# A change to a kernel

A Trainium2 kernel in raw Bass. Each change is traced through the code before it is run; then its result is given, and at the end why.

## The inputs

From the reference program:

~~~python
D_MODEL = 1024
BATCH = 1
SEQ = 256
DEPTH = 4
N_MIXERS = 3
N_A_LAYERS = (DEPTH + 2) // 3
N_B_LAYERS = (DEPTH + 1) // 3
N_C_LAYERS = DEPTH // 3
RMS_EPS = 1e-6
CONV_W = 3
NA_HEAD_DIM = 64
NA_HEADS = D_MODEL // NA_HEAD_DIM
GRID_W = 64
NA_MAX_ROWS = 8
NA_COLS = 16
NA_QCOLS = 16
NA_SPAN = NA_QCOLS + NA_COLS
HYENA_ORDER = 2
HYENA_BANDS = 16
HYENA_EMB = 1 + 2 * HYENA_BANDS
HYENA_FILTER_HIDDEN = 64
HYENA_DECAY_TARGET = 1e-2
HYENA_FAST_DECAY = 0.3
HYENA_SLOW_DECAY = 1.5
FFN_HIDDEN = ((8 * D_MODEL + 3 * 256 - 1) // (3 * 256)) * 256
DEPTH_2 = 1
N_META = 16
CHUNK = 128
META_PAD = (-N_META) % CHUNK
RET_HEADS = 8
RET_DK = 64
RET_DV = 128
RET_QK_W = RET_HEADS * RET_DK
RET_V_W = RET_HEADS * RET_DV
MLA_HEADS = 8
MLA_Q_RANK = 384
MLA_KV_RANK = 256
MLA_NOPE = 64
MLA_ROPE = 32
MLA_DV = 64
MLA_QK = MLA_NOPE + MLA_ROPE
D_FF = ((-(-8 * D_MODEL // 3) + 255) // 256) * 256
ROPE_BASE = 10000.0
GN_EPS = 1e-5
D_IN = int(sum(SPLIT_SIZES))
def setup_inputs(seed=0):
    out = dict(first_inputs(seed))
    for name, value in second_inputs(seed + 1).items():
        if name != "x":
            out[name + "_2"] = value
    return out
def setup_inputs(seed=0):
    import zlib
    import numpy as np
    out = dict(_drawn_inputs(seed))
    spreads = {}
    factors = {'b_q_norm_g': 8.0,
     'b_k_norm_g': 8.0,
     'b_rpb': 8.0,
     'c_short_b': 7.004,
     'c_f_b1': 8.0,
     'c_f_b2': 8.0,
     'c_f_freq': 8.0,
     'norm_mix_w_2': 8.0,
     'ret_gn_w_2': 8.0,
     'mla_q_norm_w_2': 8.0,
     'mla_kv_norm_w_2': 8.0,
     'norm_ffn_w_2': 7.53}
    for name, (base, spread) in spreads.items():
        noise = np.random.default_rng([zlib.crc32(name.encode()), seed]).standard_normal(out[name].shape)
        drawn = base * np.exp(spread * noise) if base else spread * noise
        out[name] = __import__('jax').numpy.asarray(drawn.astype(out[name].dtype))
    for name, factor in factors.items():
        out[name] = (out[name] * factor).astype(out[name].dtype)
    return out
~~~

## The kernel

This version passes the check below. Parts that the changes do not touch are left out, as marked.

~~~python
import math
from contextlib import ExitStack
import numpy as np
import concourse.bass as bass
from concourse import mybir
F32 = mybir.dt.float32
F32R = mybir.dt.float32r
ALU = mybir.AluOpType
ACT = mybir.ActivationFunctionType
AXX = mybir.AxisListType.X
P = 128
D = 1024
C = D // P
SEQ, META = 256, 16
L = SEQ + META
# ... lines 16 to 33 left out
def _vec_layout():
    at = 0
    for name, n in (("mix_g", DEPTH * C), ("ffn_g", DEPTH * C), ("a_conv", 2 * 3 * C), ("c_conv", 3 * 24),
                    ("c_bias", 24), ("c_skip", 2 * C), ("mix_w2", C), ("ffn_w2", C), ("final_w", C), ("gn_w", C),
# ... lines 38 to 42 left out
NVEC = _vec_layout()
# ... lines 44 to 50 left out
NCON = _con_layout()
# ... lines 52 to 56 left out
class Phase:
    def __init__(self, name, panels, k, panel0, tile0, bank0, tiles, block0):
        self.name, self.n, self.k, self.p0, self.t0, self.b0 = name, panels, k, panel0, tile0, bank0
# ... lines 60 to 87 left out
YR = {"in0": 0, "in3": C, "mrg": 2 * C}
# ... lines 89 to 93 left out
class Chain:
    def __init__(self, eng, sem):
        self.eng, self.sem, self.n = eng, sem, 0
    def __call__(self, ins):
        self.n = self.n + 1
        ins.then_inc(self.sem, 1)
        self.eng.wait_ge(self.sem, self.n)
def build(nc, a, out):
    ctx = ExitStack()
    def sem(name):
        return ctx.enter_context(nc.semaphore(name))
# ... lines 105 to 115 left out
    x = sb("x", [P, C, L])
    hyx = overlay("hyx", [("ab", [P, 2, 2, HC], F32), ("ut", [P, 2, HC], F32), ("am", [P, 2, HC], F32)])
    mlx = overlay("mlx", [("s", [P, 3, 2, L], F32), ("pt", [P, 2, 3, SEQ], F32)])
    xh = sb("xh", [P, C, L], F32R)
    xl = sb("xl", [P, C, L], F32R)
    vec = sb("vec", [P, NVEC])
    con = sb("con", [P, NCON])
# ... lines 123 to 135 left out
    start = overlay("start", [("conv", [P, 40 * 256], F32), ("filt_in", [EMB, SEQ + P], F32),
                              ("filt_w2", [FHID, P], F32), ("filt_x", [P, SEQ], F32)])
    filt_in, filt_w2, filt_x = start["filt_in"], start["filt_w2"], start["filt_x"]
    ffn = overlay("ffn", [("hh", [P, FC, L], F32R), ("hl", [P, FC, L], F32R)])
    Y = [("yh", [P, C, L], F32R), ("yl", [P, C, L], F32R)]
    cm = overlay("conv", Y + [("c", [P, C, SEQ], F32), ("cv", [P, C, SEQ], F32), ("cu", [P, 2, SEQ + 2], F32)])
# ... lines 142 to 156 left out
    RETY = [("retyh", [P, C, L], F32R), ("retyl", [P, C, L], F32R)]
# ... lines 158 to 164 left out
        return t[:].rearrange("p a b -> p (a b)")[:, 0:MH * MDV]
    mla_vt = [flat(silu), flat(square), flat(gate)]
    latent_sq = [silu[:, 0, :], silu[:, 1, :], square[:, 0, :], square[:, 1, :], gate[:, 0, :]]
    latent_rr = [sumsq, root]
    uv = [rt["t"][:, 4 * i:4 * i + 2, :].rearrange("p a b -> p (a b)")[:, 0:MH * MDV] for i in range(2)]
    ml = overlay("mla", ML0 + [("c", [P, 6, L], F32), ("kr", [P, 2, L], F32),
                               ("q", [P, 2, SEQ], F32), ("pad", [P, 8 * L - 2 * SEQ], F32),
                               ("res", [P, C, SEQ], F32), ("qraw", [P, SEQ], F32), ("k", [P, 2, L], F32),
                               ("mx", [P, 3, 2], F32), ("sm", [P, 3, 2], F32), ("rs", [P, 3, 2], F32),
                               ("pad2", [P, RH * SEQ - SEQ - 2 * L - 18], F32), ("g", [P, 16, SEQ], F32),
                               ("uq", [P, 3, MH * MQK], F32), ("uk", [P, 2, MH * NOPE], F32),
                               ("pad3", [P, SEQ + RH * RW + 6 * SEQ + 3 * D - 16 * SEQ - 3 * MH * MQK - 2 * MH * NOPE],
                                F32), ("tab", [P, NMTAB], F32)]) | mlx
    def filter_parts(n):
        return [hy["H"][:, 1, 2 * p:2 * p + 2, :] if n == 0 else hy["ab"][:, p] for p in range(2)]
    def magnitudes(n):
        return hy["frY"][:, 0:2, :] if n == 0 else hy["am"][:]
    def spectrum_bank(n, i):
        return bank[(0, 1, 2, 0, 2)[i] + (0 if n else 4)]
    def back_bank(u, j):
        return bank[j + (4 if u == 3 else 0)]
    def sum_bank(n):
        return bank[3 if n else 7]
    pair = gate[:].rearrange("p a b -> p (a b)")[:, 0:HC]
    middle = square[:].rearrange("p a b -> p (a b)")[0:1, 0:HC]
    mg = overlay("mrg", ML0 + [("yh2", [P, C, L], F32R), ("yl2", [P, C, L], F32R), ("r", [P, C, SEQ], F32)])
    def v(name, m=0):
        return vec[:, bass.ds(VEC[name] + m, 1)]
    def k_(name, n, rows=P):
        return con[0:rows, CON[name]:CON[name] + n]
    ident, ones = k_("ident", P), k_("ones", P)
    A = slice(META, L)
    B = slice(0, L)
    Q = slice(0, SEQ)
    def roped_cols(i):
        return A if i < 4 else B
    def latent_cols(g):
# ... lines 202 to 207 stand in the diff
    x_hi, x_lo = sem("x_hi"), sem("x_lo")
    norm_total, root_ready, rinv_ready = sem("norm_total"), sem("root_ready"), sem("rinv_ready")
    squared, sum_added = sem("squared"), sem("sum_added")
    gate_silu, hid_ready, hid_hi, hid_lo = sem("gate_silu"), sem("hid_ready"), sem("hid_hi"), sem("hid_lo")
    y_ready, y_hi, y_lo = sem("y_ready"), sem("y_hi"), sem("y_lo")
    dve_chain, act_chain, pool_chain = sem("dve_chain"), sem("act_chain"), sem("pool_chain")
    eps_set = sem("eps_set")
    filt_ps, filt_arg, filt_sin = sem("filt_ps"), sem("filt_arg"), sem("filt_sin")
    bias_loaded, bias_masked = sem("bias_loaded"), sem("bias_masked")
    na = {s: sem(f"na_{s}") for s in ("loaded", "squared", "sums", "k_root", "k_inv", "spread", "k_ready", "q_root",
                                      "q_ready", "vps", "vt", "scores", "biased", "exp", "p", "turned", "pt", "out")}
    hs = {s: sem(f"hy_{s}") for s in ("tables", "filter_in", "ws", "F", "ab", "abs", "am", "norm", "inv", "Hps", "even",
                                      "middle", "wings", "H", "turned", "ut", "U", "Y", "back", "z")}
    re = {s: sem(f"ret_{s}") for s in ("loaded", "tab", "lg", "e", "E", "silu", "rot", "roped", "vps", "vt", "scores",
                                       "sd", "yps", "squared", "yc", "vps2", "var", "rr")}
    ms = {s: sem(f"mla_{s}") for s in ("loaded", "tab", "uv", "squared", "sums", "ln", "mean", "rr", "normed", "krot", "kr", "vps", "vt",
                                       "qps", "qraw", "rot", "q", "kps", "k", "scores", "max", "exp", "p",
                                       "turned", "pt", "out")}
    gate_on = sem("gate_on")
    first_squares = sem("first_squares")
    conv_in, first_tap = sem("conv_in"), sem("first_tap")
    out_ready, stored = sem("out_ready"), sem("stored")
    SUMS = C + 1
    block = ctx.enter_context(nc.Block())
    ATT_V = [(PH["in1"].b0 + 16) % 4, (PH["in1"].b0 + 17) % 4]
    ATT_O = [(PH["in1"].b0 + 18) % 4, (PH["in1"].b0 + 19) % 4]
    GATE = PH["in_gate"]
    RET_Y = [bank[(GATE.b0 + 2) % 4], bank[(GATE.b0 + 3) % 4]]
    def gate_place(j):
        if j == 15:
            return 5, GATE.t0 + j + 4
        return (GATE.b0 + j % 2) % 4, GATE.t0 + j + (1 if j < 2 else 3)
    def unit_heads(u):
        return [4 * (u // 2) + u % 2 + 2 * i for i in range(2)]
    def by_column(ap):
        return ap.rearrange("p (c r) -> p r c", r=GRID_ROWS)
    def by_row(ap):
        return ap.rearrange("p (r c) -> p r c", r=GRID_ROWS)
    def tiles_out(ph):
# ... lines 247 to 258 stand in the diff
                p = ph.p0 + first + j + 4 * i
                slot = (ph.p0 + first + j) % RING
                if ph.p0 + first >= RING:
                    sp.wait_ge(panel_lo, p - RING + 1)
                sp.dma_start(raw[:, slot, 0:width], src[ph.block0 + first + j + 4 * i]).then_inc(loaded[slot], 16)
            if n >= 8:
                with sp.Fori(0, n // 4) as i:
                    for j in range(4):
                        one(i, j)
                for j in range(n % 4):
                    one(n // 4, j)
            else:
                for j in range(n):
                    one(0, j)
        def filter_inputs(n):
            half, order = n % 2, n // 2
            for r in range(2):
                sp.dma_start(hy["w3"][FHID * r:FHID * r + FHID, :, :],
                             a["filt_w3"][:, 2 * order:2 * order + 2, half * HC:(half + 1) * HC])\
                    .then_inc(hs["filter_in"], 16)
            sp.dma_start(hy["decay"][:], a["decay"][:, :, half * HC:(half + 1) * HC])\
                .then_inc(hs["filter_in"], 16)
# ... lines 281 to 287 stand in the diff
                sp.dma_start(at["tab"][:], a["att_tab"]).then_inc(na["loaded"], 16)
                for q in range(4):
                    panels(ph, 8 + 4 * q, 4)
                    sp.dma_start(at["bias"][:, 2 * q:2 * q + 2], a["bias"][:, 2 * q:2 * q + 2]).then_inc(bias_loaded, 16)
                panels(ph, 24, ph.n - 24)
            elif name == "in2":
                panels(ph, 0, 8)
                sp.wait_ge(panel_used, ph.p0)
                sp.dma_start(hy["fdft"][:], a["fdft"]).then_inc(hs["tables"], 16)
                sp.dma_start(hy["idft"][:], a["idft"]).then_inc(hs["tables"], 16)
                sp.dma_start(hy["hdft"][:], a["hdft"]).then_inc(hs["tables"], 16)
                filter_inputs(0)
                panels(ph, 8, 16)
            elif name == "out2":
                for n in range(1, 4):
                    if n == 2:
                        panels(ph, 0, 4)
                    sp.wait_ge(hs["ab"], 2 * n)
                    sp.wait_ge(hs["ws"], n)
                    filter_inputs(n)
                panels(ph, 4, 4)
            elif name == f"down{DEPTH - 1}":
                sp.wait_ge(panel_used, PH[f"up{DEPTH - 1}"].p0)
                sp.dma_start(rx["rel"][:], a["ret_rel"]).then_inc(re["loaded"], 16)
                sp.dma_start(rx["dec"][:], a["decays"].broadcast_to([P, 2, RH])).then_inc(re["loaded"], 16)
                sp.dma_start(rt["tab"][:], a["ret_tab"]).then_inc(re["tab"], 16)
                panels(ph, 0, ph.n)
            elif name == "in_gate":
                panels(ph, 0, 4)
                sp.wait_ge(re["vps"], 8)
                sp.wait_ge(re["roped"], 8)
                sp.dma_start(ml["tab"][:], a["mla_tab"]).then_inc(ms["tab"], 16)
                panels(ph, 4, 4)
                panels(ph, 8, 3)
                sp.wait_ge(re["scores"], 2)
                for i in range(2):
                    sp.dma_start(uv[i], a["uv"][:, i, :]).then_inc(ms["uv"], 16)
                panels(ph, 11, 5)
                sp.wait_ge(re["yps"], RH)
                sp.wait_ge(re["sd"], RH)
                sp.dma_start(ml["uq"][:], a["uq"]).then_inc(ms["loaded"], 16)
                sp.dma_start(ml["uk"][:], a["uk"]).then_inc(ms["loaded"], 16)
            else:
                panels(ph, 0, ph.n)
        for m in range(C):
            sp.wait_ge(out_ready, m + 1)
            sp.dma_start(out[:, m, :], x[:, m, A]).then_inc(stored, 16)
        sp.wait_ge(stored, 16 * C)
    @block.tensor
    def _(pe):
        def panel(ph, i, j, hi, lo, cols, ready, place=None):
# ... lines 339 to 357 left out
                        pe.wait_ge(ready[0], ready[1] + k + 1)
                    wc = slice(w * P, (w + 1) * P)
                    first = k == 0
                    last = k == (FC - 1 if ph.k == K11 else len(ks) - 1)
                    pe.matmul(ps, whi[:, slot, wc], hi[:, k, cols], start=first, stop=False)
                    pe.matmul(ps, whi[:, slot, wc], lo[:, k, cols], start=False, stop=False)
                    mm = pe.matmul(ps, wlo[:, slot, wc], hi[:, k, cols], start=False, stop=last)
                    w += 1
            mm.then_inc(panel_used, 1)
        def first_panels(ph, hi, lo, cols, ready, norm, norm_cols):
            for j in range(2):
                pe.wait_ge(panel_lo, ph.p0 + j + 1)
                pe.wait_ge(bank_free, ph.t0 + j + 1)
            for k in range(K8):
                if k == 4 and norm:
                    total(norm, norm_cols)
                pe.wait_ge(ready[0], ready[1] + k + 1)
                for j in range(2):
                    slot = (ph.p0 + j) % RING
                    ps = bank[(ph.b0 + j) % 4][:, 0:cols.stop - cols.start]
                    wc = slice(k * P, (k + 1) * P)
                    pe.matmul(ps, whi[:, slot, wc], hi[:, k, cols], start=k == 0, stop=False)
                    pe.matmul(ps, whi[:, slot, wc], lo[:, k, cols], start=False, stop=False)
                    mm = pe.matmul(ps, wlo[:, slot, wc], hi[:, k, cols], start=False, stop=k == K8 - 1)
                    if k == K8 - 1:
                        mm.then_inc(panel_used, 1)
        def total(norm, cols):
            if norm:
                pe.wait_ge(sum_added, SUMS * norm)
                mm = pe.matmul(bank[7][:, cols], ones, sumsq[:, cols], start=True, stop=True)
            else:
                pe.wait_ge(first_squares, 1)
                for k in range(C):
                    mm = pe.matmul(bank[7][:, cols], ones, cm["cv"][:, k, :], start=k == 0, stop=k == C - 1)
            mm.then_inc(norm_total, 1)
        def product(name, hi, lo, cols, ready, norm=None):
            ph = PH[name]
# ... lines 395 to 402 stand in the diff
                    for j in range(4):
                        panel(ph, i, j, hi, lo, cols, ready)
            else:
                for i in range(first, rounds):
                    for j in range(4):
                        panel(ph, i, j, hi, lo, cols, ready)
            for j in range(ph.n % 4):
                panel(ph, rounds, j, hi, lo, cols, None)
        def filter_layer(layer):
            if layer == 0:
                pe.wait_ge(filt_loaded, 32)
                w, y = filt_in[:, SEQ:SEQ + P], filt_in[:, 0:SEQ]
            else:
                pe.wait_ge(filt_sin, 1)
                w, y = filt_w2[:], filt_hid[0:FHID, :]
            pe.matmul(bank[6][:, 0:SEQ], w, y, start=True, stop=True).then_inc(filt_ps, 1)
        def attention(norm):
            ph = PH["in1"]
            def tab(name, at0, n, rows=P):
                return at["tab"][0:rows, ATAB[name] + at0:ATAB[name] + at0 + n]
            def head_sums(m):
                pe.wait_ge(na["squared"], m + 1)
                if m < 8:
                    pe.matmul(bank[4][0:NH, 0:SEQ], tab("kind", NH * m, NH), at["sq"][:, m % 4, :], start=m == 0,
                              stop=m == 7).then_inc(na["sums"], 1)
                else:
                    for r in range(2):
                        mm = pe.matmul(bank[5][:, NH * r + 2 * (m - 8):NH * r + 2 * (m - 8) + 2],
                                       at["sq"][:, m % 4, r * P:(r + 1) * P], tab("pair", 0, 2), start=True, stop=True)
                    mm.then_inc(na["sums"], 1)
            def spread(m):
                if m == 0:
                    pe.wait_ge(na["k_inv"], 1)
                if m >= 4:
                    pe.wait_ge(na["k_ready"], 2 * (m // 2) - 2)
                pe.matmul(bank[6 + m // 2 % 2][:, SEQ * (m % 2):SEQ * (m % 2) + SEQ], tab("spread", P * m, P, NH),
                          at["kr"][:], start=True, stop=True).then_inc(na["spread"], 1)
# ... lines 440 to 486 left out
            first_panels(ph, xh, xl, A, (x_lo, C * norm), norm, A)
# ... lines 488 to 509 left out
        def hyena(norm):
# ... lines 511 to 550 left out
            def out_slices(ks):
                po = PH["out2"]
                for k in ks:
                    pe.wait_ge(y_lo, YBASE["in2"] + k + 1)
                    for j in range(3):
# ... lines 556 to 563 left out
                        mm = pe.matmul(ps, wlo[:, slot, wc], hy["yh"][:, k, A], start=False, stop=k == C - 1)
                        if k == C - 1:
                            mm.then_inc(panel_used, 1)
            ph = PH["in2"]
            first_panels(ph, xh, xl, A, (x_lo, C * norm), norm, A)
# ... lines 569 to 614 left out
            out_slices(range(HJ, C))
            for j in range(3, 8):
                panel(PH["out2"], j // 4, j % 4, hy["yh"], hy["yl"], A, None)
        def retention_in(norm):
            ph = PH["in_ret"]
            first_panels(ph, xh, xl, A, (x_lo, C * norm), norm, B)
# ... lines 621 to 703 left out
        def latent():
# ... lines 705 to 721 left out
            for t in range(MH + 4):
# ... lines 723 to 732 left out
                if 2 <= t < 10:
                    if t == 2:
                        pe.wait_ge(y_lo, YBASE["ret"] + C)
# ... lines 736 to 739 left out
                    if h:
                        pe.wait_ge(ms["q"], h)
                    pe.matmul(bank[1][0:MQK, Q], rot, ml["qraw"][0:MQK, :], start=True,
                              stop=True).then_inc(ms["rot"], 1)
                    for i in range(2):
                        mm = pe.matmul(bank[0][0:NOPE, B], ml["uk"][:, i, h * NOPE:(h + 1) * NOPE],
                                       latents[:, 3 + i, :], start=i == 0, stop=i == 1)
                    mm.then_inc(ms["kps"], 1)
                h = t - 4
                if 0 <= h < MH:
                    pe.wait_ge(ms["pt"], h + 1)
                    if h >= 2 and h % 2 == 0:
                        pe.wait_ge(y_lo, YBASE["mla"] + h // 2)
                    rows = slice(MDV * (h % 2), MDV * (h % 2) + MDV)
                    for r, (t0, tn) in enumerate(JT):
                        mm = pe.matmul(bank[2][rows, Q], mla_vt[r][0:tn, h * MDV:(h + 1) * MDV],
                                       ml["pt"][0:tn, h % 2, r, :], start=r == 0, stop=r == 2)
                    mm.then_inc(ms["out"], 1)
                h = t - 1
                if 0 <= h < MH:
                    pe.wait_ge(ms["q"], h + 1)
                    pe.wait_ge(ms["k"], h + 1)
                    if h:
                        pe.wait_ge(ms["exp"], h)
                    for r, (t0, tn) in enumerate(QT):
                        mm = pe.matmul(bank[3 + r][0:tn, B], ml["q"][0:MQK, h % 2, t0:t0 + tn],
                                       ml["k"][0:MQK, h % 2, :], start=True, stop=True)
                    mm.then_inc(ms["scores"], 1)
                h = t - 3
                if 0 <= h < MH:
                    pe.wait_ge(ms["p"], h + 1)
                    if h:
                        pe.wait_ge(ms["pt"], h)
                    for r, (t0, tn) in enumerate(JT):
                        for q, (q0, qn) in enumerate(QT):
                            o = q0 + (SEQ if r == 2 else 0)
                            mm = pe.transpose(bank[6 + r % 2][0:tn, o:o + qn], ml["s"][0:qn, h % 3, q, t0:t0 + tn],
# ... lines 777 to 785 stand in the diff
                attention(norm)
            elif kind == "hyena":
                hyena(norm)
            else:
                product(f"in{layer}", xh, xl, A, (x_lo, C * norm), norm)
            if layer == 0:
                filter_layer(1)
            norm += 1
            bufs = {"conv": cm, "attention": at, "hyena": hy}[kind]
            if kind != "hyena":
                product(f"out{layer}", bufs["yh"], bufs["yl"], A, (y_lo, YBASE[f"in{layer}"]))
            product(f"up{layer}", xh, xl, A, (x_lo, C * norm), norm)
            norm += 1
            product(f"down{layer}", ffn["hh"], ffn["hl"], A, (hid_lo, FC * layer))
        retention_in(norm)
        norm += 1
        retention()
        latent()
        product("mla_out", ml["yh"], ml["yl"], A, None)
        product("w_o", mg["yh2"], mg["yl2"], A, (y_lo, YBASE["mrg"]))
        product("up4", xh, xl, A, (x_lo, C * norm), norm)
        norm += 1
        product("down4", ffn["hh"], ffn["hl"], A, (hid_lo, FC * DEPTH))
        total(norm, A)
        assert norm + 1 == NORMS
    def steps(eng, ph, first, n, step, chain=None, per=0, ahead=4, loop=True):
        crossing = first + n == ph.n and ph.next_k != ph.k
        rounds = n // 4 - (1 if crossing else 0)
        def one(i, j, split):
            step(i, j, split)
        if rounds > 1 and loop:
            start = chain.n if chain else 0
            with eng.Fori(0, rounds) as i:
                if chain:
                    chain.n = start + i * per
                for j in range(4):
                    one(i, j, ph.k)
# ... lines 823 to 834 left out
    def _(act):
# ... lines 836 to 847 left out
        def only_split(ph, first=0, n=None):
# ... lines 849 to 851 left out
        def residual_split(ph, gain, norm, cols):
            half = ph.k == K11
            def step(i, j, k):
                m = j // 2 + 2 * i if half else j + 4 * i
                if not half or j % 2:
# ... lines 857 to 860 left out
                    nc.scalar.activation(square[:, (j // 2 if half else j) % 2, cols], x[:, m, cols],
                                         ACT.Square).then_inc(squared, 1)
                split_hi(ph, 0, i, j, k)
            steps(act, ph, 0, ph.n, step, loop=gain is not None)
        def conv_tap(name, m):
            base = VEC["c_conv"] if name == "in2" else VEC["a_conv"] + (int(name[2:]) // 3) * 3 * C
            return vec[:, bass.ds(base + m, 1)]
        def first_taps(ph, first, n):
            def step(i, j, k):
# ... lines 870 to 874 left out
                else:
                    act.wait_ge(conv_in, TAPS[ph.name] - (24 if ph.name == "in3" else 0) + j + 1 + 4 * i)
                    src, dst, bias = cm["cu"][:, j % 2, 0:SEQ], cm["cv"][:, m, :], 0.0
# ... lines 878 to 901 left out
        def attention():
            ph = PH["in1"]
            def square(m):
# ... lines 905 to 907 left out
                nc.scalar.activation(at["sq"][:, m % 4, :], at["qkv"][:, m, :], ACT.Square,
# ... lines 909 to 1002 left out
        def retention():
            act.wait_ge(bank_free, tiles_out(PH["in_ret"]))
            act.wait_ge(re["E"], RH)
            for i in range(8):
# ... lines 1007 to 1013 left out
                if 2 <= i < 7:
                    c, cols = i - 2, latent_cols(0 if i - 2 < QR // P else 1)
                    act.wait_ge(bank_free, PH["in_mla"].t0 + c + 5)
                    nc.scalar.activation(latent_sq[c][:, cols], latents[:, c, A if c < QR // P else B],
                                         ACT.Square).then_inc(ms["squared"], 1)
# ... lines 1019 to 1028 left out
            for g in range(RH // 2):
                split_hi(GATE, 0, 0, 3 * g, K8)
                split_hi(GATE, 0, 0, 3 * g + 1, K8)
                for h in (2 * g, 2 * g + 1):
# ... lines 1033 to 1035 left out
                    nc.scalar.activation(gate[:, h % 2, Q], RET_Y[h % 2][:, Q], ACT.Square).then_inc(re["squared"], 1)
# ... lines 1037 to 1047 left out
        def latent():
# ... lines 1049 to 1061 left out
            act.wait_ge(bank_free, GATE.t0 + 8 + 4)
            nc.scalar.activation(g8, g8, ACT.Sigmoid).then_inc(gate_on, 1)
            for t in range(MH + 3):
                h = t
                if h < MH:
                    act.wait_ge(ms["qps"], h + 1)
                    if h:
                        act.wait_ge(ms["q"], h)
                    nc.scalar.copy(ml["qraw"][0:MQK, :], bank[0][0:MQK, Q]).then_inc(ms["qraw"], 1)
                    act.wait_ge(ms["kps"], h + 1)
                    if h >= 2:
                        act.wait_ge(ms["scores"], h - 1)
                    nc.scalar.copy(ml["k"][NOPE:MQK, h % 2, :], keys_roped[NOPE:MQK, 0, :])
                    nc.scalar.copy(ml["k"][0:NOPE, h % 2, :], bank[0][0:NOPE, B]).then_inc(ms["k"], 1)
                h = t - 3
                if 0 <= h < MH:
                    act.wait_ge(ms["turned"], h + 1)
                    if h >= 2:
                        act.wait_ge(ms["out"], h - 1)
                    nc.scalar.copy(ml["pt"][:, h % 2, 0, :], bank[6][:, Q])
                    nc.scalar.copy(ml["pt"][0:JT[2][1], h % 2, 2, :], bank[6][0:JT[2][1], SEQ:2 * SEQ])
                    nc.scalar.copy(ml["pt"][:, h % 2, 1, :], bank[7][:, Q]).then_inc(ms["pt"], 1)
                h = t - 1
                if 0 <= h < MH:
                    act.wait_ge(ms["max"], h + 1)
                    if h >= 3:
                        act.wait_ge(ms["turned"], h - 2)
                    for r, (t0, tn) in enumerate(QT):
                        e = nc.scalar.activation(ml["s"][0:tn, h % 3, r, :], bank[3 + r][0:tn, B], ACT.Exp,
                                                 bias=ml["mx"][0:tn, h % 3, r:r + 1], scale=MQK ** -0.5,
                                                 accum_out=ml["sm"][0:tn, h % 3, r:r + 1])
                    e.then_inc(ms["exp"], 1)
                if t == 0:
                    split_hi(GATE, 0, 0, 15, K8)
                if 2 <= t < 10:
                    split_hi(PH["ret_out"], 0, 0, t - 2, K8)
            g8 = gate_rows[:, 8:16, :]
# ... lines 1099 to 1112 stand in the diff
            norm_root(norm, A)
            norm += 1
            if kind == "conv":
                only_split(ph, 0, 8)
                if layer == 0:
                    filter_sine(0)
                first_taps(ph, 8, 8)
                y_high(ph, 16, 8, cm["yh"], A, YR[f"in{layer}"])
                if layer == 0:
                    filter_sine(1)
            elif kind == "attention":
                attention()
            else:
                hyena()
            residual_split(PH[f"out{layer}"], ("ffn_g", layer * C), norm, A)
            norm_root(norm, A)
            norm += 1
            gates(PH[f"up{layer}"], layer, A)
            last = layer == DEPTH - 1
            residual_split(PH[f"down{layer}"], ("mix_w2", 0) if last else ("mix_g", (layer + 1) * C), norm,
                           B if last else A)
        norm_root(norm, B)
        norm += 1
        retention_in()
        retention()
        latent()
        ph_mo = PH["mla_out"]
        for j in range(4):
            for u in range(2):
                m = 2 * j + u
                act.wait_ge(y_ready, YR["mrg"] + m + 1)
                nc.scalar.copy(mg["yh2"][:, m, A], hid[:, u, Q]).then_inc(y_hi, 1)
            split_hi(ph_mo, 0, 0, j, K8)
        residual_split(PH["w_o"], ("ffn_w2", 0), norm, A)
        norm_root(norm, A)
        norm += 1
        gates(PH["up4"], DEPTH, A)
        residual_split(PH["down4"], None, norm, A)
        norm_root(norm, A)
# ... lines 1152 to 1158 stand in the diff
            bias = at["bias"][:].rearrange("p u (i r) k -> p (u i) (r k)", i=2)
            mask = at["tab"][:, ATAB["mask"]:ATAB["mask"] + 2 * P]
            for h in range(NH):
                pool.wait_ge(panel_lo, PH["up0"].p0 + 26 + h)
                nc.gpsimd.tensor_tensor(bias[:, h], bias[:, h], mask, ALU.add).then_inc(bias_masked, 1)
        mask_bias()
    def dve_steps(*args):
        steps(nc.vector, *args, ahead=3)
    @block.vector
    def _(dve):
        link = Chain(dve, dve_chain)
        V = nc.vector
        def split_lo(ph, first, i, j, k):
            if k is None:
                return
            p = ph.p0 + first + j + 3
            dve.wait_ge(panel_hi, p + 1 + 4 * i)
            V.tensor_tensor(wlo[:, p % RING, 0:k * P], raw[:, p % RING, 0:k * P],
                            whi[:, p % RING, 0:k * P].bitcast(F32), ALU.subtract).then_inc(panel_lo, 1)
        def norm_inv(norm, cols):
            dve.wait_ge(root_ready, norm + 1)
            V.tensor_scalar(mean_sq[:, cols], bank[7][:, cols], 1.0 / D, EPS, ALU.mult, ALU.add)
            link(V.reciprocal(rinv[:, cols], root[:, cols]))
            link(V.scalar_tensor_tensor(out=newton[:, cols], in0=mean_sq[:, cols], scalar=-0.5, in1=rinv[:, cols],
                                        op0=ALU.mult, op1=ALU.mult))
            link(V.tensor_tensor(newton[:, cols], newton[:, cols], rinv[:, cols], ALU.mult))
            V.scalar_tensor_tensor(out=rinv[:, cols], in0=newton[:, cols], scalar=1.5, in1=rinv[:, cols],
                                   op0=ALU.add, op1=ALU.mult).then_inc(rinv_ready, 1)
            dve.wait_ge(rinv_ready, norm + 1)
        def x_low(m, gain, cols, norm):
            dve.wait_ge(x_hi, C * norm + m + 1)
            V.scalar_tensor_tensor(out=xl[:, m, cols], in0=x[:, m, cols], scalar=gain,
                                   in1=xh[:, m, cols].bitcast(F32), op0=ALU.mult,
                                   op1=ALU.subtract).then_inc(x_lo, 1)
        def residual(ph, gain, cols, norm, next_cols):
            w = slice(0, cols.stop - cols.start)
            V.memset(sumsq[:], 0.0).then_inc(sum_added, 1)
            def step(i, j, k):
# ... lines 1197 to 1204 left out
                if not half or j % 2:
                    if gain is not None:
                        x_low(m, v(gain[0], gain[1] + m), next_cols, norm)
                    dve.wait_ge(squared, C * (norm - 1) + m + 1)
# ... lines 1209 to 1212 left out
        def scaled(ph, first, n, dst, keep=None):
# ... lines 1214 to 1226 left out
        def feed_forward(ph, index, cols):
            w = slice(0, cols.stop - cols.start)
            g0 = index * FC
# ... lines 1230 to 1251 left out
        def short_conv(layer):
            ph, ai = PH[f"in{layer}"], layer // 3
            link(V.memset(cm["cu"][:], 0.0))
            dve_steps(ph, 0, 8, scaled(ph, 0, 8, lambda j, m: cm["c"][:, m, :]))
            if layer == 0:
                filter_argument(0)
            def conv_step(i, j, k):
                m = j + 4 * i
                cu, cv = cm["cu"][:, j % 2], cm["cv"][:, m, :]
                w = VEC["a_conv"] + ai * 3 * C
# ... lines 1262 to 1265 left out
                V.tensor_tensor(cu[:, 1:SEQ + 1], up[:, j % 2, 0:SEQ], cm["c"][:, m, :], ALU.mult).then_inc(conv_in, 1)
                split_lo(ph, 8, i, j, k)
                dve.wait_ge(first_tap, TAPS[ph.name] + j + 1 + 4 * i)
                for t in (1, 2):
                    link(V.scalar_tensor_tensor(out=cv, in0=cu[:, t:t + SEQ], scalar=vec[:, bass.ds(w + t * C + m, 1)],
                                                in1=cv, op0=ALU.mult, op1=ALU.add))
            dve_steps(ph, 8, 8, conv_step, link, 8)
            ready0, y0 = YR[f"in{layer}"], YBASE[f"in{layer}"]
            def step(i, j, k):
# ... lines 1275 to 1279 left out
                V.tensor_tensor(hid[:, j % 2, 0:SEQ], up[:, j % 2, 0:SEQ], cm["cv"][:, m, :],
# ... lines 1281 to 1283 left out
                V.tensor_tensor(cm["yl"][:, m, A], hid[:, j % 2, 0:SEQ], cm["yh"][:, m, A].bitcast(F32),
                                ALU.subtract).then_inc(y_lo, 1)
            dve_steps(ph, 16, 8, step)
        def y_from_bank(bufs, c, ps, cols, y0, order=lambda ap: ap):
# ... lines 1288 to 1369 left out
        def hyena():
            ph = PH["in2"]
            link(V.memset(hy["rawz"][:], 0.0))
            def conv_step(i, j, k):
# ... lines 1374 to 1380 left out
                for t in (1, 2):
                    link(V.scalar_tensor_tensor(out=z, in0=rz[:, t:t + SEQ],
                                                scalar=vec[:, bass.ds(VEC["c_conv"] + t * 24 + m, 1)], in1=z,
                                                op0=ALU.mult, op1=ALU.add))
            dve_steps(ph, 0, 12, conv_step, link, 8)
            def wing_weights(n):
                dve.wait_ge(hs["filter_in"], 48 * (n + 1))
                V.scalar_tensor_tensor(out=pair, in0=hy["w3"][:, 1, :], scalar=con[:, CON["sign"]:CON["sign"] + 1],
# ... lines 1389 to 1430 left out
            for n in range(4):
# ... lines 1432 to 1453 left out
                for j in range(HJ):
# ... lines 1455 to 1457 left out
                    link(V.tensor_scalar(t, z[:, cc, :], v("c_skip", order * C + cc), None, ALU.mult))
# ... lines 1459 to 1572 left out
                if 0 <= h < MH and h % 2:
                    dve.wait_ge(ms["out"], h + 1)
                    y_from_bank(ml, h // 2, bank[2][:, Q], A, YBASE["mla"])
                h = t - 2
                if 0 <= h < MH:
                    dve.wait_ge(ms["exp"], h + 1)
                    link(V.reciprocal(ml["rs"][:, h % 3, :], ml["sm"][:, h % 3, :]))
                    for r, (t0, tn) in enumerate(QT):
                        s = ml["s"][0:tn, h % 3, r, :]
                        e = V.tensor_scalar(s, s, ml["rs"][0:tn, h % 3, r:r + 1], None, ALU.mult)
                    e.then_inc(ms["p"], 1)
                if t == 0:
                    gate_tile(15)
                if 2 <= t < 10:
                    j = t - 2
                    dve.wait_ge(panel_used, ph_ro.p0 + j + 1)
                    dve.wait_ge(gate_on, 1)
                    V.tensor_tensor(mg["r"][:, j, :], bank[5][:, Q], gate_rows[:, j, :], ALU.mult).then_inc(bank_free, 1)
                    split_lo(ph_ro, 0, 0, j, K8)
                h = t
                if h < MH:
                    q = ml["q"][0:MQK, h % 2, :]
                    dve.wait_ge(ms["qraw"], h + 1)
                    if h >= 2:
                        dve.wait_ge(ms["scores"], h - 1)
                    V.tensor_tensor(q, ml["qraw"][0:MQK, :], cos[:, A], ALU.mult)
                    dve.wait_ge(ms["rot"], h + 1)
                    link(V.tensor_tensor(up[0:MQK, 0, Q], bank[1][0:MQK, Q], sin[:, A], ALU.mult))
                    V.tensor_tensor(q, q, up[0:MQK, 0, Q], ALU.add).then_inc(ms["q"], 1)
                h = t - 1
                if 0 <= h < MH:
                    dve.wait_ge(ms["scores"], h + 1)
                    for r in range(2):
                        e = V.tensor_reduce(ml["mx"][:, h % 3, r:r + 1], bank[3 + r][:, B], AXX, ALU.max)
                    link(e)
                    V.tensor_scalar(ml["mx"][:, h % 3, :], ml["mx"][:, h % 3, :], -MQK ** -0.5, None,
                                    ALU.mult).then_inc(ms["max"], 1)
# ... lines 1610 to 1621 stand in the diff
        def filter_argument(layer):
            dve.wait_ge(filt_ps, layer + 1)
            F_, S_ = slice(0, P), slice(0, SEQ)
            arg, turns, r = up[F_, 0, S_], up[F_, 1, S_], filt_x[:]
            bias = v(("f_b1", "f_b2")[layer])[F_, :]
            link(V.tensor_scalar(arg, bank[6][F_, S_], bias, v("f_freq")[F_, :], ALU.add, ALU.mult))
            link(V.tensor_scalar(turns, arg, 1 / (2 * math.pi), ROUND, ALU.mult, ALU.add))
            link(V.tensor_scalar(turns, turns, -ROUND, None, ALU.add))
            link(V.scalar_tensor_tensor(out=arg, in0=turns, scalar=-TWO_PI_HI, in1=arg, op0=ALU.mult, op1=ALU.add))
            link(V.scalar_tensor_tensor(out=arg, in0=turns, scalar=-TWO_PI_LO, in1=arg, op0=ALU.mult, op1=ALU.add))
            V.tensor_scalar(r, arg, PI_IN, -PI_IN, ALU.min, ALU.max).then_inc(filt_arg, 1)
            dve.wait_ge(filt_arg, layer + 1)
        norm = 0
        for layer, kind in enumerate(KINDS):
            norm_inv(norm, A)
            norm += 1
            if kind == "conv":
                short_conv(layer)
                if layer == 0:
                    filter_argument(1)
            elif kind == "attention":
                attention()
            else:
                hyena()
            residual(PH[f"out{layer}"], ("ffn_g", layer * C), A, norm, A)
            norm_inv(norm, A)
            norm += 1
            feed_forward(PH[f"up{layer}"], layer, A)
            last = layer == DEPTH - 1
            residual(PH[f"down{layer}"], ("mix_w2", 0) if last else ("mix_g", (layer + 1) * C), A, norm,
                     B if last else A)
        norm_inv(norm, B)
        norm += 1
        retention()
        latent()
        dve.wait_ge(gate_on, 2)
        ph_mo = PH["mla_out"]
        for j in range(4):
            dve.wait_ge(panel_used, ph_mo.p0 + j + 1)
            for u in range(2):
                m = 2 * j + u
                V.tensor_tensor(up[:, u, Q], bank[(ph_mo.b0 + m) % 4][:, Q], gate_rows[:, 8 + m, :],
                                ALU.mult).then_inc(bank_free, 1)
                dve.wait_ge(bank_free, ph_mo.t0 + m + 5)
                V.tensor_tensor(hid[:, u, Q], up[:, u, Q], mg["r"][:, m, :], ALU.add).then_inc(y_ready, 1)
            split_lo(ph_mo, 0, 0, j, K8)
            for u in range(2):
                m = 2 * j + u
                dve.wait_ge(y_hi, YBASE["mrg"] + m + 1)
                V.tensor_tensor(mg["yl2"][:, m, A], hid[:, u, Q], mg["yh2"][:, m, A].bitcast(F32),
                                ALU.subtract).then_inc(y_lo, 1)
        residual(PH["w_o"], ("ffn_w2", 0), A, norm, A)
# ... lines 1674 to 1678 left out
        for m in range(C):
# ... lines 1680 to 1682 left out
def shape_constants():
    f = np.float32
    con = np.zeros((P, NCON), f)
    con[:, CON["ident"]:CON["ident"] + P] = np.eye(P)
    con[:, CON["ones"]:CON["ones"] + P] = 1
    con[:, CON["sign"]] = np.where(np.arange(P) < FHID, 1, -1)
# ... lines 1689 to 1719 left out
    lag = np.arange(RW)[None] + META - SEQ - i[:, None]
# ... lines 1721 to 1750 left out
    return con, att, ret, rel, mla, fdft, hdft, idft, z[steps].T, decay
def lay_out(w):
    cols = lambda t: t.reshape(-1, P).T
# ... lines 1754 to 1788 left out
    vec = np.concatenate([
# ... lines 1790 to 1794 left out
    con, att_tab, ret_tab, ret_rel, mla_tab, fdft, hdft, idft, zT, decay = shape_constants()
# ... lines 1796 to 1802 left out
    return {
        "xT": chunked(w["x"][0].T), "metaT": chunked(w["meta_tokens_2"].T), "vec": vec, "con": con,
        "w8": np.stack(w8), "w11": np.stack(w11), "bias": bias, "att_tab": att_tab,
        "filt_in": np.concatenate([zT, twice(w["c_f_w1"][0])], 1), "filt_w2": twice(w["c_f_w2"][0]),
# ... lines 1807 to 1811 left out
def kernel(**inputs):
# ... lines 1813 to 1818 left out
    out = nc.dram_tensor("out", (P, C, SEQ), F32, kind="ExternalOutput").ap()
# ... lines 1820 to 1822 left out
~~~

## The check

Each version is built for the chip and then run in the instruction-level simulator with its race detector on. The run must end, and the outputs must be finite and agree with the reference within bounds. A version can fail by a data race, a semaphore race, a deadlock, NaN or inf, wrong values, a read of memory that it has not written, or a refusal by the build. The simulator fills memory that was never written with NaN and refuses most reads of bytes that still belong to an earlier tile.

## Change 1, to the kernel above

~~~diff
--- before.py
+++ after.py
@@ -202,6 +202,7 @@
         return Q if g == 0 else B
     loaded = [sem(f"panel_loaded{i}") for i in range(RING)]
     start_loaded = sem("start_loaded")
+    x_loaded = sem("x_loaded")
     filt_loaded = sem("filt_loaded")
     panel_hi, panel_lo, panel_used = sem("panel_hi"), sem("panel_lo"), sem("panel_used")
     bank_free = sem("proj_bank_free")
@@ -247,12 +248,9 @@
         return ph.t0 + ph.tiles + 4
     @block.sync
     def _(sp):
-        sp.dma_start(x[:, :, A], a["xT"]).then_inc(start_loaded, 16)
-        sp.dma_start(x[:, :, 0:META], a["metaT"]).then_inc(start_loaded, 16)
-        sp.dma_start(vec[:], a["vec"]).then_inc(start_loaded, 16)
-        sp.dma_start(con[:], a["con"]).then_inc(start_loaded, 16)
-        sp.dma_start(filt_in[:], a["filt_in"]).then_inc(filt_loaded, 16)
-        sp.dma_start(filt_w2[:], a["filt_w2"]).then_inc(filt_loaded, 16)
+        sp.dma_start(x[:, 0:C // 2, A], a["xT"][:, 0:C // 2]).then_inc(x_loaded, 16)
+        sp.dma_start(vec[:], a["vec"]).then_inc(x_loaded, 16)
+        sp.dma_start(x[:, C // 2:C, A], a["xT"][:, C // 2:C]).then_inc(x_loaded, 16)
         def panels(ph, first, n):
             src, width = (a["w8"], K8 * P) if ph.k == K8 else (a["w11"], K11 * P)
             def one(i, j):
@@ -281,7 +279,12 @@
         for name in ORDER:
             ph = PH[name]
             if name == "in0":
-                panels(ph, 0, 4)
+                panels(ph, 0, 2)
+                sp.dma_start(con[:], a["con"]).then_inc(start_loaded, 16)
+                panels(ph, 2, 2)
+                sp.dma_start(filt_in[:], a["filt_in"]).then_inc(filt_loaded, 16)
+                sp.dma_start(filt_w2[:], a["filt_w2"]).then_inc(filt_loaded, 16)
+                sp.dma_start(x[:, :, 0:META], a["metaT"]).then_inc(start_loaded, 16)
                 panels(ph, 4, 20)
             elif name == "up0":
                 panels(ph, 0, 8)
@@ -395,8 +398,13 @@
             rounds, first = ph.n // 4, 0
             if norm is not None:
                 first_panels(ph, hi, lo, cols, ready, norm, cols)
+                if norm == 0:
+                    pe.wait_ge(start_loaded, 32)
+                    total(0, cols)
                 for j in range(2, 4):
                     panel(ph, 0, j, hi, lo, cols, ready)
+                if norm == 0:
+                    filter_layer(0)
                 first = 1
             if rounds - first > 1:
                 with pe.Fori(first, rounds) as i:
@@ -777,9 +785,6 @@
                                               k_("ident", P)[0:qn, 0:qn])
                     mm.then_inc(ms["turned"], 1)
             pe.wait_ge(y_lo, YBASE["mla"] + 4)
-        pe.wait_ge(start_loaded, 64)
-        filter_layer(0)
-        total(0, A)
         norm = 0
         for layer, kind in enumerate(KINDS):
             if kind == "attention":
@@ -1099,14 +1104,15 @@
             act.wait_ge(bank_free, GATE.t0 + 16 + 4)
             nc.scalar.activation(g8, g8, ACT.Sigmoid).then_inc(gate_on, 1)
         act.wait_ge(eps_set, 1)
-        act.wait_ge(start_loaded, 64)
-        nc.scalar.activation(cm["cv"][:], x[:, :, A], ACT.Square).then_inc(first_squares, 1)
         def filter_sine(layer):
             act.wait_ge(filt_arg, layer + 1)
             nc.scalar.activation(filt_hid[:], filt_x[:], ACT.Sin).then_inc(filt_sin, 1)
         for p in range(RING):
             act.wait_ge(loaded[p], 16)
             nc.scalar.copy(whi[:, p, 0:K8 * P], raw[:, p, 0:K8 * P]).then_inc(panel_hi, 1)
+            if p == 1:
+                act.wait_ge(x_loaded, 48)
+                nc.scalar.activation(cm["cv"][:], x[:, :, A], ACT.Square).then_inc(first_squares, 1)
         norm = 0
         for layer, kind in enumerate(KINDS):
             ph = PH[f"in{layer}"]
@@ -1152,7 +1158,7 @@
     @block.gpsimd
     def _(pool):
         link = Chain(pool, pool_chain)
-        pool.wait_ge(start_loaded, 64)
+        pool.wait_ge(start_loaded, 32)
         def mask_bias():
             pool.wait_ge(bias_loaded, 64)
             pool.wait_ge(na["loaded"], 16)
@@ -1610,12 +1616,13 @@
         V.memset(eps[:, 0:1], EPS)
         V.memset(eps[:, 1:2], GN_EPS).then_inc(eps_set, 1)
         V.memset(gate[:, 0, 0:2], 0.0).then_inc(bank_free, 4)
-        dve.wait_ge(start_loaded, 64)
         for m in range(C):
+            if m % (C // 2) == 0:
+                dve.wait_ge(x_loaded, 48 if m else 32)
             V.tensor_scalar(xh[:, m, A], x[:, m, A], v("mix_g", m), None, ALU.mult).then_inc(x_hi, 1)
             x_low(m, v("mix_g", m), A, 0)
-            if m in (3, 5, 7):
-                p = m // 2 - 1
+            if m in (1, 3, 7):
+                p = (1, 3, 7).index(m)
                 dve.wait_ge(panel_hi, p + 1)
                 V.tensor_tensor(wlo[:, p, 0:K8 * P], raw[:, p, 0:K8 * P], whi[:, p, 0:K8 * P].bitcast(F32),
                                 ALU.subtract).then_inc(panel_lo, 1)
~~~

### Trace

1. Hunks in order.
 - Semaphores: `x_loaded` is added.
 - SP start: `x` is loaded in two halves of C // 2 = 4 chunks. With `vec` between them, this makes three DMAs on `x_loaded`, 48 in all. `con`, `metaT` and the two filter loads leave the head.
 - SP `in0`: two panels, `con`, two panels, `filt_in`, `filt_w2`, `metaT`, then 20 panels. `start_loaded` now totals 32.
 - PE `product`: for `norm == 0`, a wait `start_loaded >= 32`, `total(0, cols)` into bank 7, then `filter_layer(0)` into bank 6 after panels 2 and 3.
 - PE head: the wait on 64, `filter_layer(0)` and `total(0, A)` are removed.
 - ACT: the squares into `cm["cv"]` move behind panel 1, with `x_loaded >= 48`.
 - Pool: the wait drops from 64 to 32.
 - DVE: waits on `x_loaded` of 32 at m = 0 and 48 at m = 4; the low panels are made at m = 1, 3, 7.

2. SP panel loads. `panels(ph, 0, 2)` fills slots 0 and 1, and `panels(ph, 2, 2)` fills slots 2 and 3. The ACT start loop `for p in range(RING)` and DVE's `p = ph.p0 + first + j + 3` suggest RING = 4, though its line is left out. If so, first = 0 and 2 skip the `panel_lo` wait, as first = 0 did before, and first = 4 takes it. Each slot has its own semaphore, so these loads cannot be mistaken for one another.

3. Does the destination of the halves cover `x`? `x[:, 0:C // 2, A]` takes chunks 0 to 3 and `x[:, C // 2:C, A]` takes 4 to 7, columns 16 to 271. The source slices are [128, 4, 256]. With `metaT` on columns 0 to 15 every byte of `x` is written and no two loads overlap.

4. DVE, the first wait. The lines are `if m % (C // 2) == 0:` and `dve.wait_ge(x_loaded, 48 if m else 32)`. At m = 0 the wait is for 32. DVE then reads `x[:, 0, A]` and `v("mix_g", 0)`, a column of `vec`. Intended: 16 from the first half of `x` plus 16 from `vec`. At m = 4 the wait is for 48, which is all three.

5. Can another set of increments make 32? SP issues all three DMAs back to back:
 - `sp.dma_start(x[:, 0:C // 2, A], ...).then_inc(x_loaded, 16)`
 - `sp.dma_start(vec[:], a["vec"]).then_inc(x_loaded, 16)`
 - `sp.dma_start(x[:, C // 2:C, A], ...).then_inc(x_loaded, 16)`

 No `sp.wait_ge` stands between them, so all three may be in flight. The order of issue on SP is not an order of completion: the Trainium skill's page on DMA bandwidth and descriptors states that completion is not FIFO per issuing engine, and that the semaphore counts up to 16 engines that finish independently. With 128 partitions each DMA uses 16 engines. A value of 32 can be 16 from `vec` and 16 from the second half, or 11 + 11 + 10 from the three with none complete. In either case part of chunks 0 to 3 may be missing when DVE starts.

6. Does anything else order the first half before DVE at m = 0? DVE's earlier instructions are memsets of `eps` and `gate`, with no wait on a load in the printed lines. The first `panel_hi` wait comes at m = 1, after two chunks are already read, and ACT makes `panel_hi` 1 from `loaded[0]` alone. So the wait for 32 is the only guard of the first read. The same DMA page names this arithmetic as a hazard, two DMAs in flight sharing one semaphore, and asks for one semaphore per in-flight slot. The finding: a wait at 32 out of 48 that different increments can meet, with an unordered read of `x` and `vec` behind it.

7. The other counts. ACT's `x_loaded >= 48` is the full total, so it is sound. `start_loaded >= 32` on PE and Pool is the total of `con` and `metaT`. `filt_loaded >= 32` is also the total of its two loads.

8. Do ACT and DVE still get `con` and the meta columns, having lost their own waits? PE waits for 32, then `total(0, cols)` increments `norm_total`. DVE's `norm_inv` waits on `root_ready`; the line in `norm_root` that waits on `norm_total` is left out, but its name and the bank 7 product point to it. The `B` columns of `x` are read only after many norms. This link closes as far as printed.

9. Is there a cycle? DVE at m = 1 needs `panel_hi` 1, at m = 3 needs 2, and ACT gives both before its wait on `x_loaded`. At m = 7 DVE needs 3, which ACT gives after the squares, and those need only loads. PE's `first_panels` needs `panel_lo` 2, given at m = 3, and `x_lo` up to 8. Chunk 7's `x_lo` precedes the m = 7 wait. PE then runs `total(0)`, and panel 2 needs `panel_lo` 3. Panel 3 needs 4, from DVE's first `split_lo` in `short_conv`, which follows `norm_inv` and so `total(0)`, already issued. `filter_layer(0)` comes after panel 3; DVE's `filter_argument(0)` follows the first eight tiles, while PE can go on to round 1. No cycle appears.

10. Banks and buffers. The first panels use banks `(ph.b0 + j) % 4`, that is 0 to 3, against 7 for the total and 6 for the filter. `cm["cv"]` is written by the squares and read by `total(0)`; `first_taps` rewrites it only after `norm_root`. `filt_in` lies past `conv` in `start`: the printed parts of `cm` take 4352 + 4096 + 516 = 8964 floats of 10240. Operands and engines are unchanged in kind.

11. Weighing. The rest of the reordering holds together in the printed lines. The partial wait `x_loaded >= 32` does not: three unordered DMAs feed it, and two meanings of 32 are possible. The data race on `x` and `vec` is its consequence, while the ambiguous wait itself is what a race detector meets first. The forecast is a semaphore race, with a data race as the next candidate. A pass would need the three loads to be taken as completing in issue order, which the skill denies.

Verdict before the run: it fails with a semaphore race (chance of passing: 12 in 100).

### Result

The version failed with a semaphore race.

~~~text
SemaphoreRace: DVE (I-10889) waits for semaphore $105 x_loaded >= 32, which can be met by SP (I-52) (incremented it to 16), SP (I-53) (incremented it to 32) and also by SP (I-53) (incremented it to 32), SP (I-54) (incremented it to 48): on hardware the wait may pass after either.
~~~

## Trying a fix

Step 5 found this: the message's I-52, I-53 and I-54 are its three loads, first half, `vec`, second half, and DVE's `x_loaded >= 32` is the wait of step 4. The second half needs its own semaphore; both DVE's later wait and ACT's 48 must follow it.

~~~diff
--- before.py
+++ after.py
@@ -203,5 +203,5 @@
     loaded = [sem(f"panel_loaded{i}") for i in range(RING)]
     start_loaded = sem("start_loaded")
-    x_loaded = sem("x_loaded")
+    x_loaded, x_rest = sem("x_loaded"), sem("x_rest")
     filt_loaded = sem("filt_loaded")
     panel_hi, panel_lo, panel_used = sem("panel_hi"), sem("panel_lo"), sem("panel_used")
@@ -251,5 +251,5 @@
         sp.dma_start(x[:, 0:C // 2, A], a["xT"][:, 0:C // 2]).then_inc(x_loaded, 16)
         sp.dma_start(vec[:], a["vec"]).then_inc(x_loaded, 16)
-        sp.dma_start(x[:, C // 2:C, A], a["xT"][:, C // 2:C]).then_inc(x_loaded, 16)
+        sp.dma_start(x[:, C // 2:C, A], a["xT"][:, C // 2:C]).then_inc(x_rest, 16)
         def panels(ph, first, n):
             src, width = (a["w8"], K8 * P) if ph.k == K8 else (a["w11"], K11 * P)
@@ -1112,5 +1112,6 @@
             nc.scalar.copy(whi[:, p, 0:K8 * P], raw[:, p, 0:K8 * P]).then_inc(panel_hi, 1)
             if p == 1:
-                act.wait_ge(x_loaded, 48)
+                act.wait_ge(x_loaded, 32)
+                act.wait_ge(x_rest, 16)
                 nc.scalar.activation(cm["cv"][:], x[:, :, A], ACT.Square).then_inc(first_squares, 1)
         norm = 0
@@ -1619,5 +1620,5 @@
         for m in range(C):
             if m % (C // 2) == 0:
-                dve.wait_ge(x_loaded, 48 if m else 32)
+                dve.wait_ge(x_rest if m else x_loaded, 16 if m else 32)
             V.tensor_scalar(xh[:, m, A], x[:, m, A], v("mix_g", m), None, ALU.mult).then_inc(x_hi, 1)
             x_low(m, v("mix_g", m), A, 0)
~~~

`x_loaded` now totals 32, exactly the first half and `vec`, and the second half alone makes its 16, so every wait names one set of loads. ACT waits for both, so the squares still follow all of `x` and `vec`. The risks are one more semaphore and a fault in the reordered start that the first error hid; steps 7 to 10 leave little room for one. Chance of passing: 86 in 100.

The patched version passed the check.

The pass bears out that DVE's wait for `x_loaded` 32 now guards its reads of the first half and of `vec`, and its wait for `x_rest` 16 those of the second half; with the other change lines kept, it shows no second fault in the simulator; the patched version was not run on a chip. It cures the fault and gives up no overlap: DVE may still start on chunks 0 to 3 while the second half loads. The forecast's "all of `x`" holds for columns `A` only; `metaT` stays on `start_loaded`.

## Why change 1 failed

The deciding rule is in the Trainium skill's DMA page: while several DMAs on one semaphore are in flight, a threshold below their total does not tell which bytes have landed. The kernel before the change waited for `start_loaded` 64, the full total of its four loads, so the order in which they completed did not matter.

A chip could read stale data too: the same page reports stale data observed on trn2 from such sharing.

The trace in hindsight. The forecast was right, and step 5 decided it; step 6 holds too, in that no printed line orders the first read otherwise. Step 2 rested on a guessed RING, and steps 8 and 9 partly on left-out lines. The patched version leaves `total(0, cols)`, `filter_layer(0)` and the loads of `con` and `metaT` where the change put them, so its pass bears out the absence of a cycle in step 9 and agrees with the link in step 8, without showing the left-out lines.

To carry over. When a load is split so that a consumer can start on its first part, look for increments of the same semaphore that the wait does not count. Such an increment is safe when it is ordered after the wait, or after the increments that the wait counts. DMAs issued one after another with no wait between them are ordered neither way, so a threshold below their total names no particular DMA.
